# A change to a kernel

A Trainium2 kernel in Tile for eight cores. Each change is traced through the code before it is run; then its result is given, and at the end why.

## The inputs

From the reference program:

~~~python
D_MODEL = 1024
BATCH = 1
SEQ = 512
DEPTH = 1
D_MIX = D_MODEL
D_CONV = 512
N_CONV_GROUPS = 8
CONV_WIDTH = 3
N_HEADS = 8
HEAD_DIM = 64
D_ATTN = N_HEADS * HEAD_DIM
D_IN = 3 * D_CONV + 3 * D_ATTN
MOBA_BLOCK = 256
MOBA_TOPK = 3
Q_CHUNK = 64
N_GROUPS = 4
EXPERTS_PER_GROUP = 8
N_EXPERTS = N_GROUPS * EXPERTS_PER_GROUP
TOP_K_INNER = 2
D_EXPERT = 512
DISPATCH_BLOCK = 256
PLE_DIM = 256
LN_EPS = 1e-5
DEEPNORM_ALPHA = (2 * DEPTH) ** 0.25
DEEPNORM_BETA = (8 * DEPTH) ** -0.25
kernel_name = "hymba_conv_moba_hmoe_deepnorm"
_drawn_inputs = setup_float32
def setup_float32(seed: int = 0) -> dict:
    key = jax.random.key(0)
    ks = jax.random.split(key, 20)
    f32 = jnp.float32
    nrm = lambda k, shape, sc: jax.random.normal(k, shape, f32) * sc
    L = DEPTH
    return {
        "x": nrm(ks[0], (BATCH, SEQ, D_MODEL), 1.0),
        "p": nrm(ks[1], (DEPTH, BATCH, SEQ, PLE_DIM), 1.0),
        "w_in": nrm(ks[2], (L, D_MODEL, D_IN), D_MODEL ** -0.5),
        "w_conv": nrm(ks[3], (L, CONV_WIDTH, D_CONV), CONV_WIDTH ** -0.5),
        "w_out": nrm(ks[4], (L, D_MIX, D_MODEL), D_MIX ** -0.5 * DEEPNORM_BETA),
        "ln1_g": 1.0 + nrm(ks[5], (L, D_MODEL), 0.02),
        "ln1_b": nrm(ks[6], (L, D_MODEL), 0.02),
        "w_router_g": nrm(ks[7], (L, D_MODEL, N_GROUPS), D_MODEL ** -0.5),
        "b_router_g": nrm(ks[8], (L, N_GROUPS), 0.01),
        "w_router_e": nrm(ks[9], (L, D_MODEL, N_EXPERTS), D_MODEL ** -0.5),
        "b_router_e": nrm(ks[10], (L, N_EXPERTS), 0.01),
        "w_gate": nrm(ks[11], (L, N_EXPERTS, D_MODEL, D_EXPERT), D_MODEL ** -0.5),
        "w_up": nrm(ks[12], (L, N_EXPERTS, D_MODEL, D_EXPERT), D_MODEL ** -0.5),
        "w_down": nrm(ks[13], (L, N_EXPERTS, D_EXPERT, D_MODEL), D_EXPERT ** -0.5 * DEEPNORM_BETA),
        "w_ple_gate": nrm(ks[14], (L, D_MODEL, D_MODEL), D_MODEL ** -0.5),
        "w_ple_proj": nrm(ks[15], (L, PLE_DIM, D_MODEL), PLE_DIM ** -0.5 * DEEPNORM_BETA),
        "ln2_g": 1.0 + nrm(ks[16], (L, D_MODEL), 0.02),
        "ln2_b": nrm(ks[17], (L, D_MODEL), 0.02),
    }
def setup_float32(seed=0):
    import zlib
    import numpy as np
    out = dict(_drawn_inputs(seed))
    spreads = {}
    factors = {'b_router_g': 21.743, 'b_router_e': 8.0, 'ln2_g': 8.181, 'ln2_b': 8.22}
    for name, (base, spread) in spreads.items():
        noise = np.random.default_rng([zlib.crc32(name.encode()), seed]).standard_normal(out[name].shape)
        drawn = base * np.exp(spread * noise) if base else spread * noise
        out[name] = __import__('jax').numpy.asarray(drawn.astype(out[name].dtype))
    for name, factor in factors.items():
        out[name] = (out[name] * factor).astype(out[name].dtype)
    return out
def setup_inputs():
    return {k: jnp.asarray(v).astype(jnp.bfloat16) for k, v in setup_float32(0).items()}
~~~

## The kernel

This version passes the check below. Parts that the changes do not touch are left out, as marked.

~~~python
import math
import concourse.bass as bass
from concourse import mybir
from concourse.kernels.custom_comms.operand import DstId, get_peer_info, remote_transfer
from concourse.libnrt import ArmIdentity
BF = mybir.dt.bfloat16
F32 = mybir.dt.float32
I32 = mybir.dt.int32
U32 = mybir.dt.uint32
ALU = mybir.AluOpType
ACT = mybir.ActivationFunctionType
AX = mybir.AxisListType
G = [list(range(8))]
ALPHA = 2.0 ** 0.25
EPS = 1e-5
CAP = 64
DEPTH = 6
BATCH_A = 15
BATCH_B = 6
BATCH_C = 1
WARM_RS1 = 0
WARM_ROUTER = 3
WARM_WALL = 6
NEG = -1.0e30
CORES = ("core_a", "core_b", "hbm")
def input_shard_spec():
    return {
        "w_gate": (None, CORES, None, None),
        "w_up": (None, CORES, None, None),
        "w_down": (None, CORES, None, None),
        "w_ple_gate": (None, None, CORES),
        "w_ple_proj": (None, None, CORES),
    }
def kernel(tc, ins, outs):
# ... lines 35 to 40 left out
    def order(later, earlier, sync=False):
        later = getattr(later, "ins", later)
        earlier = getattr(earlier, "ins", earlier)
        cls = mybir.DependencyClass.Sync if sync else mybir.DependencyClass.NoSync
        tc.add_manual_dep(later, earlier.name, mybir.DependencyInfo(cls, mybir.DependencyReason.DATA), reason="order")
    with tc.sbuf_pool(name="big", bufs=1) as big, tc.sbuf_pool(name="wk", bufs=2) as wk:
        nc.scalar.preload_act_table_set("natural_log_exp_and_others")
        ones = big.tile([128, 128], BF, name="ones")
        nc.gpsimd.memset(ones[:], 1.0)
        ident = big.tile([128, 128], BF, name="ident")
# ... lines 51 to 53 left out
        zer = big.tile([128, 512], BF, name="zer")
        nc.vector.memset(zer[:], 0.0)
        cmask = big.tile([128, 128], BF, name="cmask")
# ... lines 57 to 59 left out
        triu = big.tile([128, 128], BF, name="triu")
# ... lines 61 to 63 left out
        iotas = big.tile([128, 64], BF, name="iotas")
        nc.gpsimd.iota(iotas[:], pattern=[[1, 64]], base=1, channel_multiplier=0, allow_small_or_imprecise_dtypes=True)
        hsel = big.tile([2, 128], BF, name="hsel")
# ... lines 67 to 75 left out
        iou = big.tile([64, 32], U32, name="iou")
        nc.gpsimd.iota(iou[:], pattern=[[1, 32]], base=0, channel_multiplier=0)
        pair = big.tile([128, 128], F32, name="pair")
# ... lines 79 to 83 left out
        sgn = big.tile([128, 1], F32, name="sgn")
        nc.vector.memset(sgn[0:64], 1.0)
        nc.vector.memset(sgn[64:128], -1.0)
        sel = big.tile([128, 4, 64], BF, name="sel")
        nc.vector.memset(sel[:], 0.0)
        selr = big.tile([128, 16], F32, name="selr")
# ... lines 90 to 94 left out
        epst = big.tile([128, 1], F32, name="epst")
        nc.vector.memset(epst[:], EPS)
        lnat = big.tile([128, 1], F32, name="lnat")
        nc.vector.memset(lnat[:], math.log(ALPHA))
        def P(i):
            return tc.keep_in_program_order(i)
        def mm(*a, **k):
            return P(nc.tensor.matmul(*a, **k))
        def tr(*a, **k):
            return P(nc.tensor.transpose(*a, **k))
        part2 = big.tile([128, 4, 1024], BF, name="part2")
        xs = []
        for t in range(4):
            xt_ = big.tile([128, 1024], BF, name=f"x{t}", tag=f"x{t}")
            P(nc.sync.dma_start(out=xt_[:], in_=x[t * 128 : (t + 1) * 128, :]))
            xs.append(xt_)
        wi = big.tile([128, 8, 6, 64], BF, name="wi", tag="wi")
# ... lines 112 to 114 left out
        wo = big.tile([128, 1024], BF, name="wo", tag="wo")
# ... lines 116 to 118 left out
        wcv = big.tile([128, 3], BF, name="wcv")
# ... lines 120 to 123 left out
        wcf = big.tile([128, 3], F32, name="wcf")
        nc.gpsimd.tensor_copy(out=wcf[0:64, :], in_=wcv[0:64, :])
        cdg = big.tile([128, 3, 64], BF, name="cdg")
# ... lines 127 to 134 left out
        gbr = big.tile([2, 4, 512], BF, name="gbr")
        for i, n in enumerate(("ln1_g", "ln1_b", "ln2_g", "ln2_b")):
            nc.gpsimd.dma_start(out=gbr[:, i, :], in_=ins[n][0].rearrange("(h d) -> h d", h=2))
        wre = big.tile([128, 2, 4, 32], BF, name="wre")
        wrg = big.tile([128, 2, 4, 4], BF, name="wrg")
        with nc.allow_non_contiguous_dma(reason="tiny"):
            nc.gpsimd.dma_start(out=wre[:], in_=ins["w_router_e"][0].rearrange("(h p j) e -> p h j e", h=2, j=4))
            nc.gpsimd.dma_start(out=wrg[:], in_=ins["w_router_g"][0].rearrange("(h p j) e -> p h j e", h=2, j=4))
        wr = big.tile([128, 8, 40], BF, name="wr")
# ... lines 144 to 146 left out
        rb = big.tile([1, 40], BF, name="rb")
# ... lines 148 to 150 left out
        wga = big.tile([128, 4, 8, 512], BF, name="wga")
        wua = big.tile([128, 4, 8, 512], BF, name="wua")
        wda = big.tile([128, 4, 4, 1024], BF, name="wda")
        wg, wu, wd = ([w[:, e] for e in range(4)] for w in (wga, wua, wda))
        p_sb = big.tile([128, 4, 256], BF, name="p_sb")
        wpp = big.tile([128, 2, 128], BF, name="wpp")
        wpg = big.tile([128, 8, 128], BF, name="wpg")
        queue = []
        def pieces(tile_, src, n):
            k = tile_.shape[1]
            for i in range(n):
                sl = slice(i * k // n, (i + 1) * k // n)
                queue.append((tile_[:, sl, :], src[:, sl, :]))
        queue.append((wpp[:], ins["w_ple_proj"][0].rearrange("(p k) c -> p k c", k=2)))
        queue.append(
            (
                wpg[:].rearrange("p (h j) c -> p h j c", h=2),
                ins["w_ple_gate"][0].rearrange("(h p j) c -> p h j c", h=2, j=4),
            )
        )
        queue.append((p_sb[:], ins["p"][0, 0].rearrange("(t q) d -> q t d", q=128)))
        for e in range(4):
            pieces(wg[e], ins["w_gate"][0, e].rearrange("(k p) f -> p k f", p=128), 4)
            pieces(wu[e], ins["w_up"][0, e].rearrange("(k p) f -> p k f", p=128), 4)
        for cs, n in ((slice(0, 512), 2), (slice(512, 768), 1), (slice(768, 1024), 1)):
            for e in range(4):
                src = ins["w_down"][0, e].rearrange("(k p) d -> p k d", p=128)
                pieces(wd[e][:, :, cs], src[:, :, cs], n)
        issued = []
        def weights(n, gate=None):
            for i in range(n):
                if not queue:
                    return
                dst, src = queue.pop(0)
                d = P(nc.sync.dma_start(out=dst, in_=src))
                if len(issued) >= DEPTH:
                    order(d, issued[-DEPTH], sync=True)
                if gate is not None and i == 0:
                    order(d, gate, sync=True)
                issued.append(d)
        weights(BATCH_A)
        pv_id = nc.vector.partition_id()
        pg_id = nc.gpsimd.partition_id()
        selx = big.tile([128, 4, 64], BF, name="selx")
# ... lines 195 to 197 left out
        xT = big.tile([128, 8, 512], BF, name="xT")
        qT = big.tile([64, 512], BF, name="qT")
        kT = big.tile([64, 512], BF, name="kT")
        v_sb = big.tile([128, 4, 64], BF, name="v_sb")
        mixT = big.tile([128, 512], BF, name="mixT")
        gb = {n: big.tile([128, 512], BF, name=n) for n in ("ln1_g", "ln1_b", "ln2_g", "ln2_b")}
        with tc.psum_pool(name="ps1", bufs=2) as ps:
            def warm1(n):
                wt = ps.tile([128, 512], F32, name="wt1", tag="po", bufs=1)
                for i in range(n):
                    mm(wt[:], lhsT=zer[:, 0:128], rhs=zer[:], start=(i == 0), stop=(i == n - 1))
            warm1(5)
            for t in range(4):
                pta = ps.tile([128, 5, 128], BF, name="xta", tag="tp")
                ptb = ps.tile([128, 3, 128], BF, name="xtb", tag="mm")
# ... lines 213 to 217 left out
            def project(outs_, k0, k1):
                for k in range(k0, k1):
                    for half, (ap, s) in enumerate(outs_):
                        mm(
                            ap[half * 64 : half * 64 + 64, :],
                            lhsT=wi[:, k, s, :],
                            rhs=xT[:, k, :],
                            start=(k == 0),
                            stop=(k == 7),
                        )
            pq = ps.tile([128, 512], F32, name="pq", tag="tp")
            pk = ps.tile([128, 512], F32, name="pk", tag="tp")
# ... lines 230 to 232 left out
            scA = ps.tile([128, 512], F32, name="scA", tag="scA", bufs=1)
            scB = ps.tile([128, 512], F32, name="scB", tag="scB", bufs=1)
            scC = ps.tile([128, 256], F32, name="scC", tag="scC", bufs=1)
            sc = [scB[:, 384:512], scC[:, :], scB[:, 0:384], scA[:, :]]
            pr, ri = [None] * 4, [None] * 4
            def scores(t):
                n = (t + 1) * 128
                mm(sc[t], lhsT=qT[:, t * 128 : n], rhs=kT[:, 0:n], start=True, stop=False)
                mm(sc[t][:, t * 128 : n], lhsT=ident[:], rhs=cmask[:], start=False, stop=True)
            nms = [wk.tile([128, 1], F32, name=f"nm{t}") for t in range(4)]
            def row_max(t):
                P(nc.vector.tensor_reduce(out=nms[t][:], in_=sc[t], axis=AX.X, op=ALU.max, negate=True))
            def softmax(t):
                pr[t] = big.tile([128, (t + 1) * 128], BF, name=f"pr{t}")
                rs = wk.tile([128, 1], F32, name=f"rs{t}")
                P(
                    nc.scalar.activation(
                        out=pr[t][:], in_=sc[t], func=ACT.Exp, bias=nms[t][:], scale=1.0, accum_out=rs[:]
                    )
                )
                r = wk.tile([128, 1], F32, name=f"ri{t}")
                P(nc.vector.reciprocal(out=r[:], in_=rs[:]))
                ri[t] = big.tile([128, 128], BF, name=f"dg{t}")
                P(nc.vector.tensor_scalar(out=ri[t][:], in0=ident[:], scalar1=r[:], scalar2=None, op0=ALU.mult))
            pTs_ = [None] * 4
            def probs_t(t, tag):
                ptp = ps.tile([128, 4, 128], F32, name="ptp", tag=tag, bufs=1 if tag == "scB" else 2)
                for kb in range(t + 1):
                    mm(ptp[:, kb, :], lhsT=pr[t][:, kb * 128 : (kb + 1) * 128], rhs=ri[t][:], start=True, stop=True)
                pT = big.tile([128, 4, 128], BF, name=f"pT{t}")
                if t < 1:
                    P(nc.vector.tensor_copy(out=pT[:, 0 : t + 1, :], in_=ptp[:, 0 : t + 1, :]))
                else:
                    P(nc.scalar.copy(out=pT[:, 0 : t + 1, :], in_=ptp[:, 0 : t + 1, :]))
                pTs_[t] = pT
            def values(t):
                n = (t + 1) * 128
                for kb in range(t + 1):
                    mm(
                        po[0:64, t * 128 : n],
                        lhsT=v_sb[:, kb, :],
                        rhs=pTs_[t][:, kb, :],
                        start=(kb == 0),
                        stop=(kb == t),
                    )
            pvT = ps.tile([128, 512], F32, name="pvT", tag="mm")
            pcb = ps.tile([128, 512], F32, name="pcb", tag="mm")
# ... lines 280 to 287 left out
            vT = big.tile([64, 512], BF, name="vT")
            P(nc.scalar.copy(out=vT[:], in_=pvT[0:64, :]))
            cbs = big.tile([128, 512], F32, name="cbs", tag="fc")
            P(nc.scalar.copy(out=cbs[64:128, :], in_=pcb[64:128, :]))
            pch = ps.tile([128, 512], F32, name="pch", tag="po", bufs=1)
            pcc = ps.tile([128, 512], F32, name="pcc", tag="tp")
# ... lines 294 to 296 left out
            ccs = big.tile([64, 512], F32, name="ccs", tag="fb")
            u = big.tile([64, 514], BF, name="u")
# ... lines 299 to 307 left out
            pvt = ps.tile([128, 4, 64], BF, name="pvt", tag="scA", bufs=1)
# ... lines 309 to 314 left out
            yc = [ps.tile([128, 256], F32, name=f"yc{g}", tag=("scC", "tp")[g], bufs=(1, 2)[g]) for g in range(2)]
            for g in range(2):
# ... lines 317 to 325 left out
                P(
                    nc.vector.tensor_tensor(
                        out=mixT[64:128, cs], in0=yc[g][64:128, :], in1=cbs[64:128, cs], op=ALU.mult
                    )
                )
            po = ps.tile([128, 512], F32, name="po", tag="po", bufs=1)
            for t in (3, 2, 0, 1):
                values(t)
            for g in range(2):
                cs = slice(g * 256, (g + 1) * 256)
                P(nc.scalar.copy(out=mixT[0:64, cs], in_=po[0:64, cs]))
        ps_cm = tc.psum_pool(name="ps2", bufs=2, reuse_waits="tile")
        ps = ps_cm.__enter__()
        def warm(n, cols=512):
            if n == 0:
                return
            wt = ps.tile([128, 512], F32, name="wt", tag="b")
            for i in range(n):
                mm(wt[:, 0:cols], lhsT=zer[:, 0:128], rhs=zer[:, 0:cols], start=(i == 0), stop=(i == n - 1))
        part1 = big.tile([128, 4, 1024], BF, name="part1")
        rs1 = big.tile([128, 4, 1024], BF, name="rs1")
        for h in range(2):
            for t in range(4):
                if t < 2:
                    pm = ps.tile([128, 512], F32, name="pm", tag="b")
                else:
                    pm = ps.tile([128, 512], F32, name="pm", tag="c", bufs=3)
                mm(pm[:], lhsT=mixT[:, t * 128 : (t + 1) * 128], rhs=wo[:, h * 512 : (h + 1) * 512], start=True, stop=True)
                dst = part1[:, t, h * 512 : (h + 1) * 512]
                if t % 2 == 0:
                    last_pm = nc.vector.tensor_scalar(out=dst, in0=pm[:], scalar1=1.0 / ALPHA, scalar2=None, op0=ALU.mult)
                else:
                    last_pm = nc.scalar.mul(out=dst, in_=pm[:], mul=1.0 / ALPHA)
        PIECES = ((0, 0, 512), (1, 0, 256), (1, 256, 256))
        mark = big.tile([1, 8], F32, name="mark")
        marks = iter(range(8))
        def marker():
            i = next(marks)
            return P(nc.gpsimd.memset(mark[:, i : i + 1], 0.0))
        def send_partial(c, src, dst, i):
            h, c0, n = PIECES[i]
            return c.remote_dma_broadcast_einops(
                dst[:, :, h * 512 + c0 : h * 512 + c0 + n],
                src[:, :, h * 512 + c0 : h * 512 + c0 + n],
                remote_sem=c.sems[i],
                rearrange="R (S p) t c -> S (R p) t c",
                sizes={"t": 4, "p": 16},
            )
        def wait_partials(c, dst, i, tot):
            h, c0, n = PIECES[i]
            c.wait_inc(c.sems[i], tot, acquire=[dst[:, :, h * 512 + c0 : h * 512 + c0 + n]])
        def sum_partials(dst, i, acc, last):
            h, c0, n = PIECES[i]
            rows = slice(h * 64, (h + 1) * 64)
            for c1 in range(c0, c0 + n, 256):
                for t in range(4):
                    mm(
                        acc[c1 // 256][rows, :],
                        lhsT=sel[:, t, :],
                        rhs=dst[:, t, h * 512 + c1 : h * 512 + c1 + 256],
                        start=False,
                        stop=(last and t == 3),
                    )
        def layer_norm(z, g, b, dst, wa, wb):
            st = wk.tile([128, 2, 6], F32, name="st")
            for c in range(2):
                nc.vector.bn_stats(out=st[:, c, :], in_=z[c][:])
            mv = wk.tile([128, 3], F32, name="mv")
            nc.vector.bn_aggr(out=mv[:, 0:2], in_=st[:])
            nc.vector.tensor_tensor(out=mv[:, 2:3], in0=mv[:, 0:1], in1=sgn[:], op=ALU.mult)
            pp = ps.tile([128, 3], F32, name="pp", tag="sm", bufs=1)
            warm(wa)
            mm(pp[:], lhsT=pair[:], rhs=mv[:], start=True, stop=True)
            warm(wb)
            ms = wk.tile([128, 3], F32, name="ms")
            nc.vector.tensor_copy(out=ms[:], in_=pp[:])
            var = wk.tile([128, 1], F32, name="var")
            nc.vector.scalar_tensor_tensor(
                out=var[:], in0=ms[:, 2:3], scalar=ms[:, 2:3], in1=ms[:, 1:2], op0=ALU.mult, op1=ALU.add
            )
            lv = wk.tile([128, 1], F32, name="lv")
            nc.scalar.activation(out=lv[:], in_=var[:], func=ACT.Ln, bias=epst[:], scale=ALPHA * ALPHA)
            rstd = wk.tile([128, 1], F32, name="rstd")
            nc.scalar.activation(out=rstd[:], in_=lv[:], func=ACT.Exp, scale=-0.5, bias=lnat[:])
            a = big.tile([128, 512], F32, name="za", tag="fa")
            for c in range(2):
                cs = slice(c * 256, (c + 1) * 256)
                nc.vector.scalar_tensor_tensor(
                    out=a[:, cs], in0=z[c][:], scalar=ms[:, 0:1], in1=g[:, cs], op0=ALU.subtract, op1=ALU.mult
                )
            for dc, cs in dst:
                nc.vector.scalar_tensor_tensor(
                    out=dc, in0=a[:, cs], scalar=rstd[:], in1=b[:, cs], op0=ALU.mult, op1=ALU.add
                )
            return a, rstd
        def broadcast_gb(i, n):
            pgb = ps.tile([128, 512], F32, name="pgb", tag="b")
            mm(pgb[:], lhsT=hsel[:], rhs=gbr[:, i, :], start=True, stop=True)
            if i == 0:
                nc.vector.tensor_copy(out=gb[n][:], in_=pgb[:])
            else:
                P(nc.scalar.copy(out=gb[n][:], in_=pgb[:]))
        acc1 = [ps.tile([128, 256], F32, name="acc", tag=f"acc{c}", bufs=1) for c in range(2)]
        def base(acc, rhs, rows=slice(0, 128), start=False):
            for c in range(2):
                mm(
                    acc[c][rows, :],
                    lhsT=ident[:, 0 : rows.stop - rows.start],
                    rhs=rhs[:, c * 256 : (c + 1) * 256],
                    start=start,
                    stop=False,
                )
        with tc.collective(replica_groups=G, shared_outs=[rs1[:]], sems=len(PIECES)) as c:
            tot = [send_partial(c, part1, rs1, i) for i in range(len(PIECES))]
            weights(BATCH_B, marker())
            for c0 in range(2):
                for t in range(4):
                    for h in range(2):
                        mm(
                            acc1[c0][h * 64 : (h + 1) * 64, :],
                            lhsT=selx[:, t, :],
                            rhs=xs[t][:, h * 512 + c0 * 256 : h * 512 + c0 * 256 + 256],
                            start=(t == 0),
                            stop=False,
                        )
            broadcast_gb(0, "ln1_g")
            broadcast_gb(1, "ln1_b")
            pTs = big.tile([128, 2, 4, 128], BF, name="pTs")
            pTp = ps.tile([128, 2, 4, 128], BF, name="pTp", tag="sm", bufs=1)
            for k in range(2):
                for t in range(4):
                    tr(pTp[:, k, t, :], p_sb[:, t, :].rearrange("p (q k) -> p k q", k=2)[:, k, :], ident[:])
            P(nc.vector.tensor_copy(out=pTs[:], in_=pTp[:]))
            for i in range(len(PIECES)):
                wait_partials(c, rs1, i, tot[i])
                sum_partials(rs1, i, acc1, True)
        x1b = big.tile([128, 512], BF, name="x1b")
        ppj = ps.tile([128, 4, 128], F32, name="ppj", tag="c", bufs=3)
        for t in range(4):
            for k in range(2):
                mm(ppj[:, t, :], lhsT=pTs[:, k, t, :], rhs=wpp[:, k, :], start=(k == 0), stop=(k == 1))
        pjs = big.tile([128, 4, 128], F32, name="pjs", tag="fc")
        P(nc.scalar.mul(out=pjs[:], in_=ppj[:], mul=0.5 / ALPHA))
        a1, rstd1 = layer_norm(acc1, gb["ln1_g"], gb["ln1_b"], [(x1b[:], slice(0, 512))], 3, 2)
        broadcast_gb(2, "ln2_g")
        broadcast_gb(3, "ln2_b")
        every = big.tile([128, 4, 1024], BF, name="every", tag="wi")
        wall = big.tile([128, 4, 32], BF, name="wall")
        plr = big.tile([128, 8, 128], BF, name="plr")
        nc.vector.memset(plr[64:128], 0.0)
        cc_ = tc.collective(replica_groups=G, shared_outs=[every[:], wall[:], plr[0:64]], sems=4)
        c = cc_.__enter__()
        tot = []
        for h in range(2):
            got = c.remote_dma_broadcast_einops(
                every[:, :, h * 512 : (h + 1) * 512],
                x1b[h * 64 : (h + 1) * 64, :],
                remote_sem=c.sems[(0, 3)[h]],
                repeat="R (t p) c -> S (R p) t c",
                sizes={"t": 4, "p": 16},
            )
            tot.append(got)
        weights(BATCH_C, marker())
        x1Tp = ps.tile([128, 4, 128], BF, name="x1Tp", tag="sm", bufs=1)
        x1v = x1b[:].rearrange("p (q j) -> p j q", j=4)
        for j in range(4):
            tr(x1Tp[:, j, :], x1v[:, j, :], ident[:])
        warm(2)
        x1To = big.tile([128, 4, 128], BF, name="x1To")
        nc.vector.tensor_copy(out=x1To[:], in_=x1Tp[:])
        pl = ps.tile([64, 40], F32, name="pl", tag="sm", bufs=1)
        mm(pl[:], lhsT=ones[0:1, 0:64], rhs=rb[:], start=True, stop=False)
        for k in range(8):
            h, j = k // 4, k % 4
            mm(pl[:], lhsT=x1To[:, j, h * 64 : (h + 1) * 64], rhs=wr[:, k, :], start=False, stop=(k == 7))
        gtop = big.tile([64, 8], F32, name="gtop")
        nc.vector.max(out=gtop[:], in_=pl[:, 32:40])
        ngm = big.tile([64, 1], F32, name="ngm")
        nc.vector.tensor_scalar(out=ngm[:], in0=gtop[:, 0:1], scalar1=-1.0, scalar2=None, op0=ALU.mult)
        ge = big.tile([64, 4], F32, name="ge")
        gs = big.tile([64, 1], F32, name="gs")
        nc.scalar.activation(out=ge[:], in_=pl[:, 32:36], func=ACT.Exp, bias=ngm[:], scale=1.0, accum_out=gs[:])
        gidx = big.tile([64, 8], U32, name="gidx")
        nc.vector.max_index(out=gidx[:], in_max=gtop[:], in_values=pl[:, 32:40])
        pen = big.tile([64, 4], F32, name="pen")
# ... lines 511 to 513 left out
        ml = big.tile([64, 4, 8], F32, name="ml")
        nc.vector.scalar_tensor_tensor(
# ... lines 516 to 519 left out
            op0=ALU.mult,
            op1=ALU.add,
        )
        mlf = ml[:].rearrange("p g e -> p (g e)")
        etop = big.tile([64, 8], F32, name="etop")
        nc.vector.max(out=etop[:], in_=mlf)
        eidx = big.tile([64, 8], U32, name="eidx")
        nc.vector.max_index(out=eidx[:], in_max=etop[:], in_values=mlf)
        e2 = big.tile([64, 1], F32, name="e2")
        e2i = nc.scalar.activation(out=e2[:], in_=etop[:, 0:1], func=ACT.Exp, bias=etop[:, 1:2], scale=-1.0)
        eq = big.tile([64, 2, 32], F32, name="eq")
# ... lines 531 to 536 left out
        dn = big.tile([64, 1], F32, name="dn")
        nc.vector.tensor_scalar(out=dn[:], in0=e2[:], scalar1=1.0, scalar2=gs[:], op0=ALU.add, op1=ALU.mult)
        wt1 = big.tile([64, 32], F32, name="wt1")
        gate_op = nc.vector.scalar_tensor_tensor(
            out=wt1[:], in0=eq[:, 1], scalar=e2[:], in1=eq[:, 0], op0=ALU.mult, op1=ALU.add
        )
        rdn = big.tile([64, 1], F32, name="rdn")
        nc.vector.reciprocal(out=rdn[:], in_=dn[:])
        wtok = big.tile([64, 32], BF, name="wtok")
        wtok_op = nc.vector.tensor_scalar(out=wtok[:], in0=wt1[:], scalar1=rdn[:], scalar2=None, op0=ALU.mult)
        n = c.remote_dma_broadcast_einops(
            wall[:],
            wtok[:],
            remote_sem=c.sems[1],
            repeat="R (t p) c -> S (R p) t c",
            sizes={"t": 4, "p": 16},
        )
        weights(len(queue), gate_op)
        warm(WARM_WALL - 2)
        for h in range(2):
            c.wait_inc(c.sems[(0, 3)[h]], tot[h], acquire=[every[:, :, h * 512 : (h + 1) * 512]])
        x1T = xT
        def transpose_tokens(h, g):
            pt = ps.tile([128, 4, 256], BF, name="x1tp", tag="cb"[h], bufs=(3, 2)[h])
            for t in range(2):
                src = every[:, g * 2 + t, h * 512 : (h + 1) * 512].rearrange("p (q j) -> p j q", j=4)
                for j in range(4):
                    tr(pt[:, j, t * 128 : (t + 1) * 128], src[:, j, :], ident[:])
            eng = nc.vector.tensor_copy if (h, g) == (1, 0) else nc.scalar.copy
            return P(eng(out=x1T[:, h * 4 : h * 4 + 4, g * 256 : (g + 1) * 256], in_=pt[:]))
        pgt = ps.tile([128, 4, 128], F32, name="pgt", tag="acc0", bufs=1)
        def ple_gate(t):
            for k in range(8):
                mm(
                    pgt[:, t, :],
                    lhsT=x1T[:, k, t * 128 : (t + 1) * 128],
                    rhs=wpg[:, k, :],
                    start=(k == 0),
                    stop=(k == 7),
                )
        order(transpose_tokens(0, 0), e2i)
        transpose_tokens(0, 1)
        warm(2)
        transpose_tokens(1, 0)
        ev3 = transpose_tokens(1, 1)
        ple_gate(0)
        c.wait_inc(c.sems[1], n, acquire=[wall[:]])
        mask = big.tile([128, 4, 4], BF, name="mask")
        nc.vector.tensor_scalar(
            out=mask[:], in0=wall[:, :, bass.ds(pv_id * 4, 4)], scalar1=0.0, scalar2=None, op0=ALU.is_gt
        )
        wsel = big.tile([128, 4, 4], F32, name="wsel")
# ... lines 589 to 591 left out
        ppos = ps.tile([128, 4, 4], F32, name="ppos", tag="sm", bufs=1)
        mm(ppos[:], lhsT=triu[:], rhs=mask[:], start=True, stop=False)
        for t in range(3):
            mm(
                ppos[:, t + 1 : 4, :],
                lhsT=ones[:],
                rhs=mask[:, t : t + 1, :].broadcast_to([128, 3 - t, 4]),
                start=False,
                stop=(t == 2),
            )
        sb = big.tile([128, 16], BF, name="sb")
        maskf = mask[:].rearrange("p t e -> p (t e)")
        pposf = ppos[:].rearrange("p t e -> p (t e)")
        nc.vector.scalar_tensor_tensor(out=sb[:], in0=pposf, scalar=1.0, in1=maskf, op0=ALU.add, op1=ALU.mult)
        ple_gate(1)
        ple_gate(2)
        ple_gate(3)
        order(nc.scalar.preload_act_table_set("silu_and_others"), ev3)
        slot = big.tile([128, 16], F32, name="slot")
        cmx = big.tile([1, 1], F32, name="cmx")
        cnt = big.tile([1, 1], I32, name="cnt")
        def dispatch():
            disp = big.tile([128, 4, 256], BF, name="disp", tag="x0")
# ... lines 615 to 626 left out
            dw = big.tile([128, 4, 256], BF, name="dw", tag="x1")
# ... lines 628 to 634 left out
        def combine_weights(dw, cw):
            cwp = ps.tile([128, 2, 4, 128], BF, name="cwp", tag="sm", bufs=1)
            for pr_ in range(2):
                for t in range(4):
                    tr(cwp[:, pr_, t, :], dw[:, t, pr_ * 128 : (pr_ + 1) * 128], ident[:])
            nc.vector.tensor_copy(out=cw[:], in_=cwp[:])
        disp, dw = dispatch()
        nc.vector.scalar_tensor_tensor(out=slot[:], in0=pposf, scalar=1.0, in1=maskf, op0=ALU.add, op1=ALU.mult)
        mall = big.tile([128, 4, 32], BF, name="mall")
        nc.vector.tensor_scalar(out=mall[:], in0=wall[:], scalar1=0.0, scalar2=None, op0=ALU.is_gt)
        xe = part1[:, 0:2, :].rearrange("p a (k s) -> p (a k) s", s=256)
        pls = big.tile([128, 4, 128], BF, name="pls")
        hid = big.tile([128, 4, 4, 64], BF, name="hid")
        cw = big.tile([128, 2, 4, 128], BF, name="cw")
        def experts():
            for g in range(2):
                for kk in range(2):
                    pg = ps.tile([128, 4, 128], F32, name="pg", tag="c", bufs=3)
                    for j in range(4):
                        k = kk * 4 + j
                        for t in range(4):
                            mm(
                                pg[:, j, :],
                                lhsT=every[:, t, k * 128 : (k + 1) * 128],
                                rhs=disp[:, t, g * 128 : (g + 1) * 128],
                                start=(t == 0),
                                stop=(t == 3),
                            )
                    dst = xe[:, kk * 4 : kk * 4 + 4, g * 128 : (g + 1) * 128]
                    if kk % 2 == 0:
                        P(nc.vector.tensor_copy(out=dst, in_=pg[:]))
                    else:
                        P(nc.scalar.copy(out=dst, in_=pg[:]))
                if g == 0:
                    sgm = big.tile([128, 4, 128], F32, name="sgm", tag="fb")
                    P(nc.scalar.activation(out=sgm[:], in_=pgt[:], func=ACT.Tanh, scale=0.5))
            P(
                nc.vector.scalar_tensor_tensor(
                    out=pls[:], in0=sgm[:], scalar=1.0, in1=pjs[:], op0=ALU.add, op1=ALU.mult
                )
            )
            n_ple = c.remote_dma_broadcast_einops(
                plr[0:64],
                pls[:],
                remote_sem=c.sems[2],
                rearrange="R (S p) t c -> S (t p) R c",
                sizes={"t": 4, "p": 16},
            )
            for e in range(4):
                pgu = ps.tile([128, 2, 4, 64], F32, name="pgu", tag="b")
                for j, w in ((0, wg[e]), (1, wu[e])):
                    for f in range(4):
                        for k in range(8):
                            mm(
                                pgu[:, j, f, :],
                                lhsT=w[:, k, f * 128 : (f + 1) * 128],
                                rhs=xe[:, k, e * 64 : (e + 1) * 64],
                                start=(k == 0),
                                stop=(k == 7),
                            )
                sg = wk.tile([128, 4, 64], F32, name="sg")
                nc.scalar.activation(out=sg[:], in_=pgu[:, 0], func=ACT.Silu)
                nc.vector.tensor_tensor(out=hid[:, e], in0=sg[:], in1=pgu[:, 1], op=ALU.mult)
                if e == 0:
                    combine_weights(dw, cw)
            return n_ple
        ysb = part1[:, 2:4, :]
        def down(pr_, cs):
            n = cs.stop - cs.start
            py = ps.tile([128, 512], F32, name="py", tag="c", bufs=3)
            for j in range(2):
                for f in range(4):
                    mm(
                        py[j * 64 : (j + 1) * 64, 0:n],
                        lhsT=hid[:, pr_ * 2 + j, f, :],
                        rhs=wd[pr_ * 2 + j][:, f, cs],
                        start=(f == 0),
                        stop=(f == 3),
                    )
            if pr_ == 0:
                nc.vector.tensor_copy(out=ysb[:, pr_, cs], in_=py[:, 0:n])
            else:
                nc.scalar.copy(out=ysb[:, pr_, cs], in_=py[:, 0:n])
        n_ple = experts()
        pcnt = ps.tile([128, 32], F32, name="pcnt", tag="acc0", bufs=1)
        for t in range(4):
# ... lines 721 to 723 left out
        x1f = big.tile([128, 512], F32, name="x1f", tag="wo")
        P(nc.gpsimd.tensor_scalar(out=x1f[:], in0=a1[:], scalar1=rstd1[:], scalar2=None, op0=ALU.mult))
        P(nc.gpsimd.tensor_tensor(out=x1f[:], in0=x1f[:], in1=gb["ln1_b"][:], op=ALU.add))
        rlo = big.tile([128, 512], BF, name="rlo")
        P(nc.gpsimd.tensor_tensor(out=rlo[:], in0=x1f[:], in1=x1b[:], op=ALU.subtract))
        c.wait_inc(c.sems[2], n_ple, acquire=[plr[0:64]])
        cc_.__exit__(None, None, None)
        acc2 = [ps.tile([128, 256], F32, name="acc", tag=f"acc{c}", bufs=1) for c in range(2)]
        with tc.collective(replica_groups=G, shared_outs=[rs1[:]], sems=len(PIECES)) as c:
            tot = []
            def columns(i):
                h, c0, n = PIECES[i]
                return slice(h * 512 + c0, h * 512 + c0 + n), n
            def downs(i):
                for pr_ in range(2):
                    down(pr_, columns(i)[0])
            def combine(i):
                cs, n = columns(i)
                for t in range(4):
                    if t < 2:
                        pc = ps.tile([128, 512], F32, name="pc", tag="b")
                    else:
                        pc = ps.tile([128, 512], F32, name="pc", tag="c", bufs=3)
                    for pr_ in range(2):
                        mm(pc[:, 0:n], lhsT=cw[:, pr_, t, :], rhs=ysb[:, pr_, cs], start=(pr_ == 0), stop=(pr_ == 1))
                    if t % 2 == 1:
                        P(nc.scalar.copy(out=part2[:, t, cs], in_=pc[:, 0:n]))
                    else:
                        P(nc.vector.tensor_copy(out=part2[:, t, cs], in_=pc[:, 0:n]))
                tot.append(send_partial(c, part2, rs1, i))
            downs(0)
            downs(1)
            combine(0)
            downs(2)
            combine(1)
            combine(2)
            for g in range(2):
                half = plr[:, g * 4 : g * 4 + 4, :].rearrange("p r c -> p (r c)")
                base(acc2, half, slice(g * 64, (g + 1) * 64), start=True)
            base(acc2, x1b[:])
            base(acc2, rlo[:])
            for i, (h, c0, n) in enumerate(PIECES):
                wait_partials(c, rs1, i, tot[i])
        def residual_norm(src):
            for i in range(len(PIECES)):
                sum_partials(src, i, acc2, True)
            ob = [big.tile([128, 256], BF, name=f"ob{c}") for c in range(2)]
            dst = [(ob[c][:], slice(c * 256, (c + 1) * 256)) for c in range(2)]
            layer_norm(acc2, gb["ln2_g"], gb["ln2_b"], dst, 0, 0)
            return ob
        fin = part1
        OUT_PIECES = ((0, 0, 0, 2), (0, 0, 2, 2), (1, 0, 0, 4), (0, 256, 0, 4), (1, 256, 0, 4))
        def write_out():
            for h, c0, t0, nt in OUT_PIECES:
                ts, cs = slice(t0, t0 + nt), slice(h * 512 + c0, h * 512 + c0 + 256)
                nc.sync.dma_start(out=out[0].rearrange("(t q) d -> q t d", q=128)[:, ts, cs], in_=fin[:, ts, cs])
        def rank_of(arm):
            return arm.logical % 8
        by_logical = {}
        for k in range(512):
            a = ArmIdentity(k, n=512)
            by_logical[(a.node_id_4, a.logical)] = a
        def route(arm):
            home = by_logical[(arm.node_id_4, arm.logical - rank_of(arm))]
            return get_peer_info(arm.pa, home.pa)
        ob = residual_norm(rs1)
        with tc.collective(replica_groups=G, shared_outs=[part1[:]], sems=len(OUT_PIECES)) as c:
            for arm in tc.SwitchCoreId([mybir.EngineType.Pool], n=512):
                to = route(arm)
                r = rank_of(arm)
                engines = [i for i in range(16) if to.peer_dma_mask >> i & 1]
                for g, (h, c0, t0, nt) in enumerate(OUT_PIECES):
                    n = len(engines) // nt
                    c.remote_dma_fused(
                        [
                            remote_transfer(
                                dst_ids=[DstId(rid=to.peer_routing_id, pnc=to.peer_pid)],
                                dma_engine_mask=sum(1 << k for k in engines[i * n : (i + 1) * n]),
                                remote_sem=c.sems[g].sem,
                                src=ob[c0 // 256][h * 64 + t * 16 : h * 64 + t * 16 + 16, :],
                                dst=fin[r * 16 : (r + 1) * 16, t, h * 512 + c0 : h * 512 + c0 + 256],
                            )
                            for i, t in enumerate(range(t0, t0 + nt))
                        ]
                    )
                if r == 0:
                    senders = [by_logical[(arm.node_id_4, arm.logical + r)] for r in range(8)]
                    for g, (h, c0, t0, nt) in enumerate(OUT_PIECES):
                        c.wait_inc(
                            c.sems[g],
                            sum(bin(route(a).peer_dma_mask).count("1") for a in senders),
                            acquire=[part1[:, t0 : t0 + nt, h * 512 + c0 : h * 512 + c0 + 256]],
                        )
            write_out()
        nmax = nc.values_load(cnt[:, :], min_val=0, max_val=512)
        with tc.If(nmax > CAP):
            nc.vector.memset(part2[:], 0.0)
            with tc.For_i(0, (nmax - 1) // CAP, 1):
                nc.vector.tensor_scalar(out=slot[:], in0=slot[:], scalar1=-float(CAP), scalar2=None, op0=ALU.add)
                nc.vector.tensor_copy(out=sb[:], in_=slot[:])
                disp2, dw2 = dispatch()
                cw2 = big.tile([128, 4, 2, 128], BF, name="cw2", tag="x2")
                cwp2 = ps.tile([128, 2, 4, 128], BF, name="cwp2", tag="sm", bufs=1)
# ... lines 827 to 830 left out
                hid2 = big.tile([128, 4, 4, 64], BF, name="hid2", tag="x3")
                with tc.For_i(0, 8, 1) as k:
                    pg = ps.tile([128, 256], F32, name="pg2", tag="c", bufs=3)
# ... lines 834 to 842 left out
                with tc.For_i(0, 4, 1) as e:
                    with tc.For_i(0, 4, 1) as f:
                        pgu = ps.tile([128, 2, 64], F32, name="pgu2", tag="b")
# ... lines 846 to 854 left out
                        sg = wk.tile([128, 64], F32, name="sg2")
# ... lines 856 to 866 left out
                for h in range(2):
                    for pr_ in range(2):
                        py = ps.tile([128, 512], F32, name="py2", tag="c", bufs=3)
                        for j in range(2):
                            for f in range(4):
                                mm(
                                    py[j * 64 : (j + 1) * 64, :],
                                    lhsT=hid2[:, pr_ * 2 + j, f, :],
                                    rhs=wd[pr_ * 2 + j][:, f, h * 512 : h * 512 + 512],
                                    start=(f == 0),
                                    stop=(f == 3),
                                )
                        nc.vector.tensor_copy(out=ysb2[:, pr_, :], in_=py[:])
                    with tc.For_i(0, 4, 1) as t:
                        pc = ps.tile([128, 512], F32, name="pc2", tag="c", bufs=3)
                        for pr_ in range(2):
                            mm(
                                pc[:],
                                lhsT=cw2[:, bass.ds(t, 1), pr_, :].squeeze(1),
                                rhs=ysb2[:, pr_, :],
                                start=(pr_ == 0),
                                stop=(pr_ == 1),
                            )
                        po2 = part2[:, bass.ds(t, 1), h * 512 : h * 512 + 512].squeeze(1)
                        nc.vector.tensor_tensor(out=po2, in0=po2, in1=pc[:], op=ALU.add)
            with tc.collective(replica_groups=G, shared_outs=[every[:]], sems=1) as c:
                n = c.remote_dma_broadcast_einops(
                    every[:],
                    part2[:],
                    remote_sem=c.sems[0],
                    rearrange="R (S p) t c -> S (R p) t c",
                    sizes={"t": 4, "p": 16},
                )
                c.wait_inc(c.sems[0], n, acquire=[every[:]])
            ob = residual_norm(every)
            with tc.collective(replica_groups=G, shared_outs=[part1[:]], sems=1) as c:
                n = sum(
                    c.remote_dma_broadcast_einops(
                        fin[:, :, h * 512 + k * 256 : h * 512 + k * 256 + 256],
                        ob[k][h * 64 : (h + 1) * 64, :],
                        remote_sem=c.sems[0],
                        repeat="R (t p) c -> S (R p) t c",
                        sizes={"t": 4, "p": 16},
# ... lines 910 to 912 left out
                )
                c.wait_inc(c.sems[0], n, acquire=[part1[:]])
                write_out()
        ps_cm.__exit__(None, None, None)
~~~

## The check

Each version is built for the chip and then run in the instruction-level simulator with its race detector on. The run must end, and the outputs must be finite and agree with the reference within bounds. A version can fail by a data race, a semaphore race, a deadlock, NaN or inf, wrong values, a read of memory that it has not written, or a refusal by the build. The simulator fills memory that was never written with NaN and refuses most reads of bytes that still belong to an earlier tile. Tile gives a tile its slot at its first write; tiles of one tag take their slots in the order in which the code first writes them, while other ready work may be reordered; a deadlock over slots is found when the kernel is built.

## Change 1, to the kernel above

~~~diff
--- before.py
+++ after.py
@@ -172,7 +172,7 @@
         for e in range(4):
             pieces(wg[e], ins["w_gate"][0, e].rearrange("(k p) f -> p k f", p=128), 4)
             pieces(wu[e], ins["w_up"][0, e].rearrange("(k p) f -> p k f", p=128), 4)
-        for cs, n in ((slice(0, 512), 2), (slice(512, 768), 1), (slice(768, 1024), 1)):
+        for cs, n in ((slice(0, 512), 2), (slice(512, 896), 1), (slice(896, 1024), 1)):
             for e in range(4):
                 src = ins["w_down"][0, e].rearrange("(k p) d -> p k d", p=128)
                 pieces(wd[e][:, :, cs], src[:, :, cs], n)
@@ -356,14 +356,15 @@
                     last_pm = nc.vector.tensor_scalar(out=dst, in0=pm[:], scalar1=1.0 / ALPHA, scalar2=None, op0=ALU.mult)
                 else:
                     last_pm = nc.scalar.mul(out=dst, in_=pm[:], mul=1.0 / ALPHA)
-        PIECES = ((0, 0, 512), (1, 0, 256), (1, 256, 256))
+        PIECES1 = ((0, 0, 512), (1, 0, 256), (1, 256, 256))
+        PIECES2 = ((0, 0, 512), (1, 0, 384), (1, 384, 128))
         mark = big.tile([1, 8], F32, name="mark")
         marks = iter(range(8))
         def marker():
             i = next(marks)
             return P(nc.gpsimd.memset(mark[:, i : i + 1], 0.0))
-        def send_partial(c, src, dst, i):
-            h, c0, n = PIECES[i]
+        def send_partial(c, src, dst, i, piece):
+            h, c0, n = piece
             return c.remote_dma_broadcast_einops(
                 dst[:, :, h * 512 + c0 : h * 512 + c0 + n],
                 src[:, :, h * 512 + c0 : h * 512 + c0 + n],
@@ -371,21 +372,24 @@
                 rearrange="R (S p) t c -> S (R p) t c",
                 sizes={"t": 4, "p": 16},
             )
-        def wait_partials(c, dst, i, tot):
-            h, c0, n = PIECES[i]
+        def wait_partials(c, dst, i, piece, tot):
+            h, c0, n = piece
             c.wait_inc(c.sems[i], tot, acquire=[dst[:, :, h * 512 + c0 : h * 512 + c0 + n]])
-        def sum_partials(dst, i, acc, last):
-            h, c0, n = PIECES[i]
+        def sum_partials(dst, piece, acc, start=False):
+            h, c0, n = piece
             rows = slice(h * 64, (h + 1) * 64)
-            for c1 in range(c0, c0 + n, 256):
+            c1 = c0
+            while c1 < c0 + n:
+                c2 = min(c0 + n, c1 // 256 * 256 + 256)
                 for t in range(4):
                     mm(
-                        acc[c1 // 256][rows, :],
+                        acc[c1 // 256][rows, c1 % 256 : c1 % 256 + c2 - c1],
                         lhsT=sel[:, t, :],
-                        rhs=dst[:, t, h * 512 + c1 : h * 512 + c1 + 256],
-                        start=False,
-                        stop=(last and t == 3),
+                        rhs=dst[:, t, h * 512 + c1 : h * 512 + c2],
+                        start=(start and t == 0),
+                        stop=(t == 3 and c2 % 256 == 0),
                     )
+                c1 = c2
         def layer_norm(z, g, b, dst, wa, wb):
             st = wk.tile([128, 2, 6], F32, name="st")
             for c in range(2):
@@ -435,8 +439,8 @@
                     start=start,
                     stop=False,
                 )
-        with tc.collective(replica_groups=G, shared_outs=[rs1[:]], sems=len(PIECES)) as c:
-            tot = [send_partial(c, part1, rs1, i) for i in range(len(PIECES))]
+        with tc.collective(replica_groups=G, shared_outs=[rs1[:]], sems=len(PIECES1)) as c:
+            tot = [send_partial(c, part1, rs1, i, piece) for i, piece in enumerate(PIECES1)]
             weights(BATCH_B, marker())
             for c0 in range(2):
                 for t in range(4):
@@ -456,9 +460,9 @@
                 for t in range(4):
                     tr(pTp[:, k, t, :], p_sb[:, t, :].rearrange("p (q k) -> p k q", k=2)[:, k, :], ident[:])
             P(nc.vector.tensor_copy(out=pTs[:], in_=pTp[:]))
-            for i in range(len(PIECES)):
-                wait_partials(c, rs1, i, tot[i])
-                sum_partials(rs1, i, acc1, True)
+            for i, piece in enumerate(PIECES1):
+                wait_partials(c, rs1, i, piece, tot[i])
+                sum_partials(rs1, piece, acc1)
         x1b = big.tile([128, 512], BF, name="x1b")
         ppj = ps.tile([128, 4, 128], F32, name="ppj", tag="c", bufs=3)
         for t in range(4):
@@ -553,7 +557,7 @@
         )
         weights(len(queue), gate_op)
         warm(WARM_WALL - 2)
-        for h in range(2):
+        def wait_tokens(h):
             c.wait_inc(c.sems[(0, 3)[h]], tot[h], acquire=[every[:, :, h * 512 : (h + 1) * 512]])
         x1T = xT
         def transpose_tokens(h, g):
@@ -574,9 +578,10 @@
                     start=(k == 0),
                     stop=(k == 7),
                 )
+        wait_tokens(0)
         order(transpose_tokens(0, 0), e2i)
         transpose_tokens(0, 1)
-        warm(2)
+        wait_tokens(1)
         transpose_tokens(1, 0)
         ev3 = transpose_tokens(1, 1)
         ple_gate(0)
@@ -712,9 +717,9 @@
                         stop=(f == 3),
                     )
             if pr_ == 0:
-                nc.vector.tensor_copy(out=ysb[:, pr_, cs], in_=py[:, 0:n])
+                P(nc.vector.tensor_copy(out=ysb[:, pr_, cs], in_=py[:, 0:n]))
             else:
-                nc.scalar.copy(out=ysb[:, pr_, cs], in_=py[:, 0:n])
+                P(nc.scalar.copy(out=ysb[:, pr_, cs], in_=py[:, 0:n]))
         n_ple = experts()
         pcnt = ps.tile([128, 32], F32, name="pcnt", tag="acc0", bufs=1)
         for t in range(4):
@@ -729,10 +734,10 @@
         c.wait_inc(c.sems[2], n_ple, acquire=[plr[0:64]])
         cc_.__exit__(None, None, None)
         acc2 = [ps.tile([128, 256], F32, name="acc", tag=f"acc{c}", bufs=1) for c in range(2)]
-        with tc.collective(replica_groups=G, shared_outs=[rs1[:]], sems=len(PIECES)) as c:
+        with tc.collective(replica_groups=G, shared_outs=[rs1[:]], sems=len(PIECES2)) as c:
             tot = []
             def columns(i):
-                h, c0, n = PIECES[i]
+                h, c0, n = PIECES2[i]
                 return slice(h * 512 + c0, h * 512 + c0 + n), n
             def downs(i):
                 for pr_ in range(2):
@@ -747,29 +752,30 @@
                     for pr_ in range(2):
                         mm(pc[:, 0:n], lhsT=cw[:, pr_, t, :], rhs=ysb[:, pr_, cs], start=(pr_ == 0), stop=(pr_ == 1))
                     if t % 2 == 1:
-                        P(nc.scalar.copy(out=part2[:, t, cs], in_=pc[:, 0:n]))
+                        ev = P(nc.scalar.copy(out=part2[:, t, cs], in_=pc[:, 0:n]))
                     else:
                         P(nc.vector.tensor_copy(out=part2[:, t, cs], in_=pc[:, 0:n]))
-                tot.append(send_partial(c, part2, rs1, i))
+                tot.append(send_partial(c, part2, rs1, i, PIECES2[i]))
+                return ev
             downs(0)
+            combine(0)
             downs(1)
-            combine(0)
             downs(2)
             combine(1)
-            combine(2)
+            ev = combine(2)
+            order(nc.scalar.preload_act_table_set("natural_log_exp_and_others"), ev)
             for g in range(2):
                 half = plr[:, g * 4 : g * 4 + 4, :].rearrange("p r c -> p (r c)")
                 base(acc2, half, slice(g * 64, (g + 1) * 64), start=True)
             base(acc2, x1b[:])
             base(acc2, rlo[:])
-            for i, (h, c0, n) in enumerate(PIECES):
-                wait_partials(c, rs1, i, tot[i])
-        def residual_norm(src):
-            for i in range(len(PIECES)):
-                sum_partials(src, i, acc2, True)
+            for i, piece in enumerate(PIECES2):
+                wait_partials(c, rs1, i, piece, tot[i])
+                sum_partials(rs1, piece, acc2)
+        def residual_norm(z):
             ob = [big.tile([128, 256], BF, name=f"ob{c}") for c in range(2)]
             dst = [(ob[c][:], slice(c * 256, (c + 1) * 256)) for c in range(2)]
-            layer_norm(acc2, gb["ln2_g"], gb["ln2_b"], dst, 0, 0)
+            layer_norm(z, gb["ln2_g"], gb["ln2_b"], dst, 0, 0)
             return ob
         fin = part1
         OUT_PIECES = ((0, 0, 0, 2), (0, 0, 2, 2), (1, 0, 0, 4), (0, 256, 0, 4), (1, 256, 0, 4))
@@ -786,7 +792,7 @@
         def route(arm):
             home = by_logical[(arm.node_id_4, arm.logical - rank_of(arm))]
             return get_peer_info(arm.pa, home.pa)
-        ob = residual_norm(rs1)
+        ob = residual_norm(acc2)
         with tc.collective(replica_groups=G, shared_outs=[part1[:]], sems=len(OUT_PIECES)) as c:
             for arm in tc.SwitchCoreId([mybir.EngineType.Pool], n=512):
                 to = route(arm)
@@ -898,7 +904,14 @@
                     sizes={"t": 4, "p": 16},
                 )
                 c.wait_inc(c.sems[0], n, acquire=[every[:]])
-            ob = residual_norm(every)
+            acc3 = [ps.tile([128, 256], F32, name="acc3", tag="c", bufs=3) for c in range(2)]
+            for piece in PIECES1:
+                sum_partials(every, piece, acc3, start=True)
+            z3 = [big.tile([128, 256], F32, name=f"z3{c}", tag=("fb", "fc")[c]) for c in range(2)]
+            for c in range(2):
+                nc.vector.tensor_copy(out=z3[c][:], in_=acc2[c][:])
+                nc.vector.tensor_tensor(out=z3[c][:], in0=z3[c][:], in1=acc3[c][:], op=ALU.add)
+            ob = residual_norm(z3)
             with tc.collective(replica_groups=G, shared_outs=[part1[:]], sems=1) as c:
                 n = sum(
                     c.remote_dma_broadcast_einops(
~~~

### Trace

1. The hunks in order.
 - Weight queue: the `wd` column slices become 0:512, 512:896, 896:1024.
 - `PIECES` splits into `PIECES1` (old values) and `PIECES2` (512, 384, 128); the helpers take a piece. `sum_partials` splits at 256-column bounds, with new start and stop rules.
 - Collective 1 uses `PIECES1`.
 - `every` is waited per half, and a `warm(2)` (PSUM tag "b") is removed.
 - The `ysb` copies get `P`.
 - Collective 2 uses `PIECES2`; the order becomes downs 0, combine 0, downs 1, downs 2, combine 1, combine 2; an activation table preload is added; sums on `acc2` move inside.
 - `residual_norm` takes z.
 - The overflow branch gets `acc3` (tag "c") and `z3` (tags "fb", "fc").

2. Weight queue. The slice loop adds 4×(2+1+1)=16 entries, and there are 3+32 others, so 51 both before and after; the batches 15, 6, 1 and `len(queue)` see the same count. Columns 0..1024 are covered without a hole: 512, 384, 128. `down(pr_, cs)` for i=1 reads `wd[...][:, f, 512:896]`, exactly one queued piece per expert; i=2 reads 896:1024. The tiles are Tile tiles, so the DMA writes order before the matmul reads.

3. Does any read of the old name survive? The printed uses of `PIECES` (among them two `sems=`, `columns`, both wait loops, `residual_norm`) are all replaced. Each changed `send_partial`, `wait_partials` and `sum_partials` call matches its new signature. Both lists have three entries, so `sems[0..2]` exist in both collectives, and each piece is sent and waited with its own `tot[i]`.

4. `sum_partials` by hand.
 - `PIECES1[0]`=(0,0,512): c1=0 gives c2=256, target `acc[0][0:64, 0:256]`; c1=256 gives c2=512, target `acc[1][0:64, 0:256]`; then the loop ends. This equals the old code.
 - `PIECES1[2]`=(1,256,256): c1=256, c2=512, `acc[1][64:128, 0:256]`, source columns 768:1024.
 - `PIECES2[1]`=(1,0,384): first `acc[0][64:128, 0:256]`, source 512:768, stop at t=3; then c1=256, c2=min(384,512)=384, `acc[1][64:128, 0:128]`, source 768:896, stop False.
 - `PIECES2[2]`=(1,384,128): c2=512, `acc[1][64:128, 128:256]`, source 896:1024, stop True.
 Every column is added once, each time with four t terms, and shapes match 128 against 128.

5. Does the missing stop on `acc2[1][64:128, 0:128]` matter when `bn_stats` reads it? The Trainium skill's page "PSUM — Partial Sum Buffer" states that `last_mm` has no observable effect on hardware and that hardware allows a synchronised read in the middle of a group. The kernel also has this shape in `ppos`: the only stop there covers `ppos[:, 3:4, :]`, and all of it is then read.

6. Do the accumulation bits hold on `acc2`? `base(..., start=True)` writes rows 0:64 and then 64:128 of each bank, full 256 columns, two quadrants each. The sums use start False, so all add, whatever the column split. The `mm` wrapper keeps program order, which places the bases before the sums. `acc2[0]` and `acc2[1]` have different tags and therefore different banks.

7. Moved sums in collective 2. Each trip runs `wait_partials(c, rs1, i, piece, tot[i])`, acquiring piece i's columns, and then the sums that read only those columns: trip 0 reads 0:512, trip 1 512:896, trip 2 896:1024. Collective 1 already places its sums inside in this form. Sends are all issued by `combine(2)`, before the first wait, and nothing a peer sends depends on this core's sums. No cycle between cores arises.

8. Order of downs and combines. `combine(0)` reads `ysb[:, pr_, 0:512]`, written by `down(0/1, 0:512)` just before. `downs(1)` writes `ysb` columns 512:896, disjoint. Tag "c" has three slots: downs(0) takes 2, `combine(0)` t=2 takes the third, t=3 reuses the first `py`, whose copy already had to end for `ysb` to be readable. Then downs(1) and downs(2) take four in turn, each emptied by a copy that depends only on earlier matmuls. Tag "b" alternates t=0 (VectorE) and t=1 (ScalarE), both emptied.
 Can `P` on the copies lock? The vector sequence is `py` pr 0, `pc` t=0, `pc` t=2; the scalar one is `py` pr 1, `pc` t=1, t=3. Both match matmul order, so no copy stands before one it needs.

9. Sends. The piece widths 384 and 128 are columns only; `R (S p) t c` still splits 128 partitions as 8×16. `part2` columns written by later combines are disjoint from those being sent. A 256-byte run is under the 512-byte line-rate figure, a speed matter.

10. Table preload. `ev` is returned by `combine(2)` as the t=3 ScalarE copy, bound on t=1 and rebound on t=3. All Silu calls feed `hid`, then `ysb`, then `part2`, so they precede `ev`. The set named holds exp and ln, used by `layer_norm` afterwards. Could a Silu run under the wrong set? Only the overflow branch comes later, and its norm already left a set other than `silu_and_others` active at that point before the change.

11. Half waits on `every`. `wait_tokens(0)` acquires columns 0:512; `transpose_tokens(0, g)` reads exactly those for g=0,1. `wait_tokens(1)` precedes `transpose_tokens(1, ·)`, and `ple_gate` and the experts come after both. The closure's `c` and `tot` are still those of `cc_` at both calls. Both halves were sent, and `wtok` too, before either wait, so none of these three sends hides behind one. Removing `warm(2)` drops one "b" tile with its own matmuls and no reader.

12. Overflow branch. `acc3` takes two of the three "c" slots after `pc2` is done; list entries are separate tiles. With `PIECES1` and start at t=0: rows 0:64 of both, rows 64:128 of `acc3[0]`, then of `acc3[1]`. Each start clears only its own bank and quadrants, and all 128×256 elements of each bank are written. Does `acc2` still hold the first sum? Tags acc0 and acc1 have no later tile in the printed lines, and nothing adds to it now, so z3 = acc2 + acc3 equals the old in-place sum.
 `z3` is [128,256] F32, 1 KiB, in slots sized for [128,512] F32; the previous tiles `sgm` and `pjs` were last read making `pls`. The add has one PSUM input and one SBUF input, legal on VectorE. `bn_stats` and the subtraction read `z3` whole after both writes. The loop variable `c` is an integer only until the next `as c`. The loop body's left-out lines do not decide this.

13. Weighing: the riskiest new access is the read of `acc2[1][64:128, 0:128]`, whose last matmul has no stop; the added `acc3`/`z3` path is second. The first is closed by the `ppos` form, the second by `start=(start and t == 0)` over full columns. No data, semaphore or slot fault remains in the printed lines, so the forecast is a pass; the leftover doubt is the builder's treatment of the 384 and 128 column sends.

Verdict before the run: it passes the check (chance of passing: 82 in 100).

### Result

The version passed the check.

## Why change 1 passed

A near version deadlocked:

~~~text
concourse.bass_interp.DeadlockException: Deadlock detected!
Core 0, ins I-1268, InstLoadActFuncSet from kernel.py::765 deadlocked waiting for instruction I-1284, InstTensorCopy from kernel.py::755 to start in instruction I-1268
Core 0, ins I-1276, InstTensorCopy from kernel.py::755 deadlocked waiting for instruction I-1268, InstLoadActFuncSet from kernel.py::765 to start in instruction I-1276
Core 0, ins I-1284, InstTensorCopy from kernel.py::755 deadlocked waiting for instruction I-1276, InstTensorCopy from kernel.py::755 to start in instruction I-1284
[cut]
~~~

From that version to this one (the hunks that bear on the fault; 6 others are left out):

~~~diff
--- before.py
+++ after.py
@@ -763,5 +763,6 @@
             downs(2)
             combine(1)
-            order(nc.scalar.preload_act_table_set("natural_log_exp_and_others"), combine(2))
+            ev = combine(2)
+            order(nc.scalar.preload_act_table_set("natural_log_exp_and_others"), ev)
             for g in range(2):
                 half = plr[:, g * 4 : g * 4 + 4, :].rearrange("p r c -> p (r c)")
~~~

The easiest place to break was the added table load. `ev = combine(2)` stands on its own line, so all ScalarE copies of `combine(2)` are traced before `nc.scalar.preload_act_table_set("natural_log_exp_and_others")`. `order(..., ev)` then makes the load follow an instruction already before it in ScalarE's program order.

The near version wrote `order(nc.scalar.preload_act_table_set("natural_log_exp_and_others"), combine(2))`. Python evaluates arguments from the left, so the load was created first. The ids agree: load I-1268, copies I-1276 and I-1284. The message gives the cycle. I-1268 waits for I-1284, the `order` edge to the returned last copy (`t` = 3). I-1284 waits for I-1276, likely the `t` = 1 copy, because both go through `P(nc.scalar.copy(...))`. I-1276 waits for I-1268; likely a copy traced after the load stays behind it on that engine.

The deciding rule is therefore from code and message: an edge must not make an instruction wait for one that a kept program order (here through `P`, `tc.keep_in_program_order`) places after it. The other order passes, as the earlier `order(nc.scalar.preload_act_table_set("silu_and_others"), ev3)` does, with `ev3` bound beforehand. The remaining differences do not appear in the message's cycle.

On a chip. No chip run of this version is shown, and a pass in the simulator leaves that open.

The trace in hindsight. The forecast was right, but partly without the real reason. Step 10 decided it: it binds `ev` to the `t` = 3 copy and orders the load after it. It checks table contents, however, and never tests where the load is created relative to that copy, which is what kept the version alive. Step 13 calls the unstopped `acc2` read the riskiest place and so misses this one.

Step 10 gives one reason wrongly: the norm before the overflow branch is the main path's `residual_norm`, since the branch's own norm comes after its loop. The pass settles the doubt over the 384 and 128 column sends in the build and simulator, and the unstopped accumulation read there. Step 10's remark on a Silu in the overflow branch rests partly on left-out lines. Whether the overflow branch ran is not shown, so `acc3` and `z3` count as not run.

To carry over. When a change orders a new instruction after the result of a call that emits instructions, check which one is created first: written as arguments of one call, left-to-right evaluation can place the later one ahead on its engine and close a cycle.
